# A change to a kernel

A Trainium2 kernel in raw Bass. Each change is traced through the code before it is run; then its result is given, and at the end why.

## The inputs

From the reference program:

~~~python
D_MODEL = 1024
BATCH = 1
SEQ = 512
DEPTH = 1
D_MIX = D_MODEL
HG_HEADS = 4
HG_DK = 128
HG_DV = 128
HG_WIDTH = HG_HEADS * HG_DV
HG_CHUNK = 64
SA_HEADS = 4
SA_HEAD_DIM = 64
SA_WIDTH = SA_HEADS * SA_HEAD_DIM
IDX_HEADS = 8
IDX_DIM = 32
IDX_TOPK_MAX = 256
IDX_TOPK_DIV = 4
Q_BLOCK = 128
CV_WIDTH = D_MIX - HG_WIDTH - SA_WIDTH
CV_WIDTH_FILTER = 31
D_FF = 4 * D_MODEL
N_MOD = 6
EPS = 1e-6
NEG_BIG = -1e30
TINY = 1e-30
IN_SIZES = (
    HG_HEADS * HG_DK,
    HG_HEADS * HG_DK,
    HG_WIDTH,
    HG_WIDTH,
    SA_WIDTH,
    SA_WIDTH,
    SA_WIDTH,
    IDX_HEADS * IDX_DIM,
    IDX_DIM,
    IDX_HEADS,
    2 * CV_WIDTH,
)
D_IN = sum(IN_SIZES)
DEPTH_2 = 2
N_MIXERS = 2
RMS_EPS = 1e-6
LN_EPS = 1e-5
CHUNK = 128
A_WIDTH = 2 * D_MODEL
A_GROUPS = 8
A_GROUP_DIM = A_WIDTH // A_GROUPS
B_WIDTH = 3 * D_MODEL // 2
B_HEADS = 12
B_HEAD_DIM = B_WIDTH // B_HEADS
CONV_WIDTH = 4
RG_C = 8.0
N_A_LAYERS = (DEPTH_2 + 1) // 2
N_B_LAYERS = DEPTH_2 // 2
def setup_inputs(seed=0):
    out = dict(first_inputs(seed))
    for name, value in second_inputs(seed + 1).items():
        if name != "x":
            out[name + "_2"] = value
    return out
def setup_inputs(seed=0):
    import zlib
    import numpy as np
    out = dict(_drawn_inputs(seed))
    spreads = {}
    factors = {'norm_mix_w': 4.0,
     'hg_onorm_w': 6.915,
     'cv_b': 23.832,
     'cv_ln_w': 30.001,
     'cv_ln_b': 64.0,
     'a_ln_w_2': 4.4,
     'a_ln_b_2': 8.0,
     'a_b_s_2': 3.26,
     'b_gate_a_b_2': 62.244,
     'b_gate_x_b_2': 31.39,
     'norm_mlp_w': 6.442}
    for name, (base, spread) in spreads.items():
        noise = np.random.default_rng([zlib.crc32(name.encode()), seed]).standard_normal(out[name].shape)
        drawn = base * np.exp(spread * noise) if base else spread * noise
        out[name] = __import__('jax').numpy.asarray(drawn.astype(out[name].dtype))
    for name, factor in factors.items():
        out[name] = (out[name] * factor).astype(out[name].dtype)
    return out
~~~

## The kernel

This version passes the check below. Parts that the changes do not touch are left out, as marked.

~~~python
from contextlib import ExitStack
import concourse.bass as bass
from concourse import mybir
P = 128
ALU = mybir.AluOpType
ACT = mybir.ActivationFunctionType
F32 = mybir.dt.float32
F32R = mybir.dt.float32r
I32 = mybir.dt.int32
AX_X = mybir.AxisListType.X
TOK = 512
D = 1024
# ... lines 13 to 16 left out
IDX_HEADS, IDX_D = 8, 32
TOPK = 128
CV, TAPS = 256, 31
CVT = CV // P
# ... lines 21 to 23 left out
B_WIDTH, B_HEADS, B_TAPS = 1536, 12, 4
# ... lines 25 to 29 left out
RING = 4
LEAD = 3
# ... lines 32 to 63 left out
U_V = U_FF + 64
U_UG = U_V + 16
U_B = U_UG + 48
U_BOUT = U_B + 2 * B_HEADS
U_END = U_BOUT + 16
H_MIX, H_OMIX, H_FF, H_HID, H_SGU, H_Y, H_RG, H_YB = 0, 8, 16, 24, 56, 64, 80, 88
# ... lines 70 to 74 left out
PARAMS = [
# ... lines 76 to 78 left out
    ("cv_w", 62), ("a_ln_w_2", 16), ("a_ln_b_2", 16), ("b_conv_b_2", 12), ("b_gate_a_b_2", 12), ("pad1", 10),
    ("b_gate_x_b_2", 12), ("b_conv_w_2", 48),
]
PCOL = {}
# ... lines 83 to 87 left out
PAR_DMAS = sum(not n.startswith("pad") for n, _ in PARAMS)
ROUNDS_AT = {6: [(1,)] * 3, 7: [(1,)] * 3, 8: [(1, 2)], 9: [(1, 2)], 10: [(1, 2, 3)], 11: [(1, 2, 3)], 12: [(1, 2, 3)],
# ... lines 90 to 97 stand in the diff
OMIX_ORDER = (6, 7, 4, 5, 0, 1, 2, 3)
OUT_BANKS, SPREAD_BANKS = (3, 1, 3, 1), (0, 1, 2, 3)
W_OUT_BANKS = (4, 5, 6, 7, 0, 1, 2, 3)
V0 = 2
assert PCOL["cv_w"] == P and PCOL["b_gate_x_b_2"] == 2 * P
class Chain:
    def __init__(self, eng, sem):
        self.eng, self.sem, self.n = eng, sem, 0
# ... lines 106 to 109 left out
    def wait(self, value=None):
# ... lines 111 to 114 left out
    def loop(self, i, start, steps, first=0):
        self.n = start + (i - first) * steps if first else start + i * steps
def build(nc, a, out):
    with ExitStack() as ctx:
        def sb(name, shape, dt=F32, where=ctx):
            return where.enter_context(nc.sbuf_tensor(name, shape, dt))
        def sem(name):
            return ctx.enter_context(nc.semaphore(name))
        banks = ctx.enter_context(nc.psum_tensor("banks", [P, 8, TOK], F32))
        xT = sb("xT", [P, KT, TOK])
        h_hi = sb("h_hi", [P, KT, TOK], F32R)
# ... lines 126 to 146 left out
        def pcol(name, n=0, count=1):
            return par[:, PCOL[name] + n:PCOL[name] + n + count]
        mix = ctx.enter_context(ExitStack())
        omix = sb("omix", [P, KT, TOK], F32, mix)
# ... lines 151 to 173 left out
        hpad = sb("hpad", [P, CVT, TAPS - 1 + TOK], F32, dsa)
        cacc = sb("cacc", [P, CVT, TOK], F32, dsa)
# ... lines 176 to 202 left out
        e0 = sb("e0", [P, 2, TOK], F32, sg)
# ... lines 204 to 207 left out
        e1 = sb("e1", [P, 2, TOK], F32, sg)
        e2 = sb("e2", [P, 2, TOK], F32, sg)
# ... lines 210 to 220 left out
        xc, t_r, t_i, t_sg, t_g, t_a, t_s, t_b = [sb(n, [P, 2, TOK], F32, rg) for n in
                                                  ("xc", "t_r", "t_i", "t_sg", "t_g", "t_a", "t_s", "t_b")]
# ... lines 223 to 228 left out
        w_used = sem("w_used")
        evac = sem("evac")
        x_new = sem("x_new")
        h_scaled = sem("h_scaled")
        h_hi_made = sem("h_hi_made")
        h_ready = sem("h_ready")
# ... lines 235 to 240 left out
        c_in, x_in, par_in, consts = sem("c_in"), sem("x_in"), sem("par_in"), sem("consts")
# ... lines 242 to 244 left out
        diag_made, taken_made, bias_made = sem("diag_made"), sem("taken_made"), sem("bias_made")
        l_made, mx_made, e_made = sem("l_made"), sem("mx_made"), sem("e_made")
# ... lines 247 to 252 stand in the diff
        q_made, f_made, g_tanh, g_made = sem("q_made"), sem("f_made"), sem("g_tanh"), sem("g_made")
        far_zero = sem("far_zero")
        lev_made, upd_made, lev_read = sem("lev_made"), sem("upd_made"), sem("lev_read")
# ... lines 256 to 262 stand in the diff
        u_aff, u_gelu, eb_made, s_mixed = sem("u_aff"), sem("u_gelu"), sem("eb_made"), sem("s_mixed")
        tap_made, a1_made, a_made, mult_made = sem("tap_made"), sem("a1_made"), sem("a_made"), sem("mult_made")
        bt_made, scanned = sem("bt_made"), sem("scanned")
        xc0_made = sem("xc0_made")
# ... lines 267 to 269 left out
        v_var, v_root, vh_made, mixed = sem("v_var"), sem("v_root"), sem("vh_made"), sem("mixed")
        u_sq, u_inner, u_tanh, g_sig = sem("u_sq"), sem("u_inner"), sem("u_tanh"), sem("g_sig")
        ug_made, ugp_made, y_out = sem("ug_made"), sem("ugp_made"), sem("y_out")
# ... lines 273 to 279 stand in the diff
        arrival = {item: d for d, item in enumerate(STREAM)}
# ... lines 281 to 284 left out
        def hi_unit(act, u, i=0):
            d = raw_index(u)
            act.wait_ge(raw_in[d % RING], 16 * (d // RING + 1) + 16 * i)
            if u >= RING:
                act.wait_ge(w_used, u - RING + 1 + RING * i)
            src, dst = raw[:, d % RING, :], w_hi[:, u % RING, :]
            if u == 2:
                for s, t in index_parts(src, dst):
                    ins = act.activation(t, s, ACT.Copy)
                ins.then_inc(split_hi, 1)
            else:
                act.activation(dst, src, ACT.Copy).then_inc(split_hi, 1)
        def lo_unit(dve, u, i=0):
            d = raw_index(u)
            dve.wait_ge(split_hi, u + 1 + RING * i)
            src, hi, dst = raw[:, d % RING, :], w_hi[:, u % RING, :].bitcast(F32), w_lo[:, u % RING, :]
            if u == 2:
                for (s, t), (_, h) in zip(index_parts(src, dst), index_parts(src, hi)):
                    ins = dve.tensor_tensor(t, s, h, ALU.subtract)
                ins.then_inc(split_lo, 1)
            else:
                dve.tensor_tensor(dst, src, hi, ALU.subtract).then_inc(split_lo, 1)
# ... lines 307 to 342 left out
            return buf[:, h, k0:k0 + P * (b + 1)]
# ... lines 344 to 349 stand in the diff
            w_in = a["w_in"][0]
            for t in range(TT):
                sp.dma_start(x_tok[:, t, :], a["x"][0, t * P:(t + 1) * P, :]).then_inc(x_in, 16)
            for d, item in enumerate(STREAM):
# ... lines 354 to 362 left out
                if item[0] == "ada":
                    _, g, kt = item
                    src = a["ada_w"][0, kt * P:(kt + 1) * P, g * D:(g + 1) * D]
                elif item[1] >= N_IN:
                    c = (item[1] - N_IN) * P
                    dst = dst.rearrange("p (k n) -> p k n", n=P)
                    src = a["w_out"][0][:, c:c + P].rearrange("(k p) n -> p k n", p=P)
                else:
                    kind = W_IN_UNITS[item[1]]
                    c = kind[1]
                    if kind[0] == "fm":
                        dst = dst.rearrange("p (k n) -> p k n", n=P)
                        src = w_in[:, c:c + P].rearrange("(k p) n -> p k n", p=P)
                    elif kind[0] == "ikw":
                        n = IDX_D + IDX_HEADS
                        dst = dst[:, 0:KT * n].rearrange("p (k n) -> p k n", n=n)
                        src = w_in[:, c:c + n].rearrange("(k p) n -> p k n", p=P)
                    elif kind[0] == "tm4":
                        dst = dst.rearrange("p (k n) -> p k n", n=256)
                        src = w_in[4 * P * kind[2]:4 * P * (kind[2] + 1), c:c + 256].rearrange("(k p) n -> p k n", p=P)
                    else:
                        dst = dst.rearrange("p (k n) -> p k n", n=512)
                        src = w_in[2 * P * kind[2]:2 * P * (kind[2] + 1), c:c + 512].rearrange("(k p) n -> p k n", p=P)
                sp.dma_start(dst, src).then_inc(raw_in[d % RING], 16)
            def stream(base, count, source, gate_tiles=False):
                with sp.Fori(0, count // RING) as i:
                    for j in range(RING):
                        u = base + j
                        sp.wait_ge(split_lo, u - RING + 1 + RING * i)
                        src, n = source(i, j)
# ... lines 393 to 429 left out
        def _(pe):
# ... lines 431 to 559 left out
            def level(l):
# ... lines 561 to 569 left out
                for h in range(HG_HEADS):
                    for c in range(TT):
# ... lines 572 to 577 left out
                        else:
                            for j0 in range(0, P, 2 * b):
                                k0, i0 = c * P + j0, c * P + j0 + b
                                last = pe.matmul(banks[j0:j0 + b, 4 + h, i0:i0 + b], hk[:, h, k0:k0 + b], hq[:, h, i0:i0 + b],
# ... lines 582 to 588 stand in the diff
                last.then_inc(mean_made, 1)
            def conv_var():
                pe.wait_ge(csq_made, CVT)
                pe.wait_ge(cen_made, CVT)
                for t in range(TT):
                    for m in range(CVT):
                        last = pe.matmul(banks[:, 2, t:t + 1], hpad[:, m, t * P:(t + 1) * P], ones_m[:, 1, 0:1],
                                         start=(m == 0), stop=(m == CVT - 1))
# ... lines 597 to 965 left out
        def _(act):
            chain = Chain(act, s_act)
            def plain_wait():
                act.wait_ge(consts, 1)
# ... lines 970 to 1006 left out
            def read_out(u):
# ... lines 1008 to 1022 left out
                if kind[0] == "ikw":
                    act.activation(ikT[0:3 * IDX_D, :], banks[0:3 * IDX_D, UNIT_BANK[u], :], ACT.Copy)
                    act.activation(ikT[3 * IDX_D:, :], banks[0:IDX_D, UNIT_BANK[u], :], ACT.Copy)
                    act.activation(iwT, banks[3 * IDX_D:, UNIT_BANK[u], :], ACT.Copy,
                                   scale=float(IDX_HEADS * IDX_D) ** -0.5).then_inc(evac, 1)
                elif c in (C_IQ, C_IQ + P):
                    act.activation(iqT[:, (c - C_IQ) // P, :], out_, ACT.Copy).then_inc(evac, 1)
                elif c in (C_SQ, C_SQ + P):
                    act.activation(sqT[:, (c - C_SQ) // P, :], out_, ACT.Copy, scale=float(SA_D) ** -0.5).then_inc(evac, 1)
                elif c in (C_SK, C_SK + P):
                    act.activation(skT[:, (c - C_SK) // P, :], out_, ACT.Copy).then_inc(evac, 1)
                elif c >= C_CU:
                    m, gate = (c - C_CU) % CV // P, (c - C_CU) // CV
                    if gate:
                        act.activation(cacc[:, m, :], out_, ACT.Sigmoid).then_inc(evac, 1)
                    else:
                        act.activation(hpad[:, m, TAPS - 1:], out_, ACT.Copy).then_inc(evac, 1)
                elif c < C_HF:
                    h = c // P
                    chain.step(act.activation(hq[:, h, :], out_, ACT.Copy, scale=float(HG_D) ** -0.5))
                    act.activation(hk[:, h, :], out_, ACT.Sigmoid).then_inc(evac, 1)
                elif c < C_HI:
                    h = (c - C_HF) // P
                    act.wait_ge(score_added, 3 * IDX_HEADS)
                    chain.step(act.activation(hf[:, h, :], out_, ACT.Sigmoid))
                    act.wait_ge(q_made, h + 1)
# ... lines 1049 to 1055 stand in the diff
            def relu_scores(g):
                n = P * (2 + g // 2)
                act.wait_ge(s_made, g + 1)
                if g >= 2:
                    act.wait_ge(score_added, 4 * (g - 1))
# ... lines 1061 to 1075 stand in the diff
                for h in range(SA_HEADS):
                    n = N_COL[b] + h
                    act.wait_ge(mx_made, SA_HEADS * b + h + 1)
                    rows = prob_rows(prob, b, h)
                    act.activation(rows, rows, ACT.Exp, bias=col[:, 0, n:n + 1], scale=-1.0, accum_out=col[:, 1, n:n + 1])\
                       .then_inc(e_made, 1)
            def read_turned(b):
# ... lines 1083 to 1085 left out
                if b == 0:
                    act.activation(pT[:, :, 0:P], banks[:, 6, :].rearrange("p (h n) -> p h n", n=P), ACT.Copy)\
# ... lines 1088 to 1091 left out
                else:
                    n = P * (b + 1)
                    act.activation(pT[:, 0:2, 0:n], banks[:, 4:6, 0:n], ACT.Copy)
                    act.activation(pT[:, 2:4, 0:n], banks[:, 6:8, 0:n], ACT.Copy).then_inc(pt_read, 1)
# ... lines 1096 to 1188 left out
            done = 0
# ... lines 1190 to 1204 left out
            def residual(base, count, units, x0, q0=None, leads=True, scaled=False):
                def turn(i, lead, done=0):
                    for j in range(RING):
                        if (lead or j + LEAD < RING) and j >= done:
                            hi_unit(act, base + j + LEAD, i)
                        if (j + 1) % units == 0 and q0 is not None:
                            t, per = j // units, RING // units
                            act.wait_ge(x_new, x0 + t + 1 + per * i)
                            act.wait_ge(sq_added, q0 + t - 1 + per * i)
                            x = xT[:, bass.ds(i * per + t, 1), :].rearrange("p a n -> p (a n)")
                            plain_wait()
                            act.activation(sqb[:, t % 2, :], x, ACT.Square).then_inc(sq_made, 1)
                            if scaled:
                                w = par[:, bass.ds(i * per + (PCOL["final_norm_w"] + t), 1)]
                                act.wait_ge(sq2_added, t + 1 + per * i)
                                plain_wait()
                                act.activation(relu[:, t % 2, :], x, ACT.Square, scale=w).then_inc(sq1_made, 1)
                                plain_wait()
                                act.activation(h_hi[:, bass.ds(i * per + t, 1), :].rearrange("p a n -> p (a n)"), x, ACT.Copy,
                                               scale=scale4[:, bass.ds(i * per + t, 1)]).then_inc(h_hi_made, 1)
# ... lines 1225 to 1266 left out
            def v_spread():
                act.wait_ge(spread_made, 3)
                act.activation(rstd[:, :], banks[:, 0, :], ACT.Copy).then_inc(spread_read, 1)
                act.activation(e2[:, 0, :], banks[:, 1, :], ACT.Copy).then_inc(spread_read, 1)
            for g in range(4):
# ... lines 1272 to 1277 left out
                for k in V_NORMS[g]:
                    act.wait_ge(h_scaled, S_SGU + k + 1)
                    act.activation(n_hi[:, k, :], sqb[:, k % 2, :], ACT.Copy).then_inc(n_hi_made, 1)
                act.wait_ge(w_used, U_V + 4 * g + 4)
                for t in range(TT + 1):
                    n, bank = 4 * g + t, 4 * (1 - g % 2) + t
                    if t < TT:
                        act.activation(vt[:, t, 512 * g:512 * (g + 1)], banks[:, bank, :], ACT.Copy, scale=rs[:, t:t + 1])\
                           .then_inc(v_copied, 1)
                        act.wait_ge(v_stat, V0 + n - 1)
                        act.activation(e0[:, t % 2, :], banks[:, bank, :], ACT.Square, scale=rs[:, t:t + 1]).then_inc(evac, 1)
# ... lines 1289 to 1313 stand in the diff
            act.wait_ge(sp_abs, 1)
            act.activation(spt[:, 1, :], spt[:, 0, :], ACT.Exp, scale=-1.0).then_inc(sp_exp, 1)
            act.wait_ge(pad_zero, 1)
            act.wait_ge(sp_ready, 1)
            def read_x(cc, i):
                act.wait_ge(w_used, U_B + cc + 1 + RING * i)
                plain_wait()
                act.activation(xc[:, cc, :], banks[:, 4 * cc, :], ACT.Identity,
                               bias=par[:, bass.ds(i * 2 + (PCOL["b_conv_b_2"] + cc), 1)],
                               scale=par[:, bass.ds(i * 2 + (PCOL["b_conv_w_2"] + B_HEADS * (B_TAPS - 1) + cc), 1)])\
                   .then_inc(xc0_made, 1)
                act.activation(xbp[:, cc, B_TAPS:], banks[:, 4 * cc, :], ACT.Copy).then_inc(evac, 1)
            def read_gates(cc, i, first):
                act.wait_ge(gates_made, cc + 1 + 2 * i)
                if not first:
                    act.wait_ge(bt_made, cc - 1 + 2 * i)
                plain_wait()
                act.activation(t_r[:, cc, :], banks[:, 4 * cc + 2, :], ACT.Sigmoid,
                               bias=par[:, bass.ds(i * 2 + (PCOL["b_gate_a_b_2"] + cc), 1)]).then_inc(evac, 1)
                plain_wait()
                act.activation(t_i[:, cc, :], banks[:, 4 * cc + 3, :], ACT.Sigmoid,
                               bias=par[:, bass.ds(i * 2 + (PCOL["b_gate_x_b_2"] + cc), 1)]).then_inc(evac, 1)
            def read_g(cc, i):
                act.wait_ge(w_used, U_B + 3 + cc + RING * i)
                act.activation(t_sg[:, cc, :], banks[:, 4 * cc + 1, :], ACT.Tanh, scale=0.5).then_inc(g_sig, 1)
            def decay_curves(i):
                for cc in range(2):
                    act.wait_ge(evac, E_RG + 2 * cc + 4 + 6 * i)
                    plain_wait()
                    act.activation(t_a[:, cc, :], t_r[:, cc, :], ACT.Exp,
                                   scale=spt[:, 1, bass.ds(i * 2 + cc, 1)]).then_inc(ra_made, 1)
                    act.wait_ge(ra_made, cc + 1 + 2 * i)
                    plain_wait()
                    act.activation(t_r[:, cc, :], t_r[:, cc, :], ACT.Tanh,
                                   scale=spt[:, 4, bass.ds(i * 2 + cc, 1)]).then_inc(rt_made, 1)
            def decay_roots(i):
# ... lines 1350 to 1352 left out
                for cc in range(2):
                    act.wait_ge(a1_made, cc + 1 + 2 * i)
                    act.wait_ge(rs_made, cc + 1 + 2 * i)
                    act.activation(t_r[:, cc, :], t_a[:, cc, :], ACT.Identity, bias=ones1[:, 0:1], scale=-1.0).then_inc(a_made, 1)
            def yb_high(cc, i):
                act.wait_ge(yb_out, cc + 1 + 2 * i)
                plain_wait()
                act.activation(yb_hi[:, bass.ds(i * 2 + cc, 1), :].rearrange("p a n -> p (a n)"), t_b[:, cc, :],
                               ACT.Copy).then_inc(h_hi_made, 1)
            def turn(i, first, more):
                hi_unit(act, U_B + 2 + LEAD, i)
                read_gates(0, i, first)
                if not first:
                    for cc in range(2):
                        yb_high(cc, i - 1)
                hi_unit(act, U_B + 3 + LEAD, i)
                read_gates(1, i, first)
                decay_curves(i)
# ... lines 1371 to 1379 stand in the diff
            hi_unit(act, U_B + 1 + LEAD)
            read_x(0, 0)
            read_x(1, 0)
            turn(0, True, True)
            with act.Fori(1, B_HEADS // 2 - 1) as i:
                turn(i, False, True)
            turn(B_HEADS // 2 - 1, False, False)
            for cc in range(2):
                yb_high(cc, B_HEADS // 2 - 1)
# ... lines 1389 to 1393 left out
            for t in range(TT):
                act.wait_ge(fin_turned, 1)
                act.activation(y_tok[:, t, 0:512], banks[:, 2 + t, :], ACT.Copy, scale=rs[:, t:t + 1]).then_inc(y_made, 1)
        @block.vector
        def _(dve):
# ... lines 1399 to 1594 left out
            def conv_centred():
                dve.wait_ge(mean_made, 1)
                for m in range(CVT):
                    dve.tensor_tensor(cacc[:, m, :], cacc[:, m, :], banks[:, 2, :], ALU.subtract).then_inc(cen_made, 1)
            def conv_scaled():
                dve.wait_ge(cspread, 1)
                for m in range(CVT):
                    dve.scalar_tensor_tensor(cacc[:, m, :], cacc[:, m, :], pcol("cv_ln_w", m), banks[:, 2, :], ALU.mult, ALU.mult)\
                       .then_inc(cn_made, 1)
            def conv_out():
                for m in range(CVT):
                    dve.wait_ge(csig_made, m + 1)
                    dve.scalar_tensor_tensor(omix[:, 6 + m, :], cacc[:, m, :], pcol("cv_ln_b", m), hpad[:, m, 0:TOK],
                                             ALU.add, ALU.mult).then_inc(oc_made, 1)
            def omix_lo(n):
                k = OMIX_ORDER[n]
                dve.wait_ge(h_hi_made, H_OMIX + n + 1)
                dve.tensor_tensor(h_lo[:, k, :], omix[:, k, :], h_hi[:, k, :].bitcast(F32), ALU.subtract).then_inc(h_ready, 1)
            def recurrence_scaled(h):
                dve.wait_ge(hspread, h + 1)
# ... lines 1615 to 1620 stand in the diff
                    for n in ADA_AT.get(u, ()):
                        ada_tile(n)
# ... lines 1623 to 1627 left out
                    decay(u - U_HF - 1)
                if U_LEVEL < u <= U_LEVEL + N_LEVELS:
# ... lines 1630 to 1635 stand in the diff
                    softmax_in(0)
                    softmax_in(1)
                if u == U_ATT + 2:
# ... lines 1639 to 1641 left out
                if u == U_ATT + 3:
                    gate(0)
                    softmax_in(2)
                if u == U_ATT + 4:
# ... lines 1646 to 1684 left out
            def residual(base, count, units, x0, q0=None, gate=None, leads=True, scaled=False, last=False, b0=0):
                per = RING // units
                def turn(i, lead, done=0):
                    for j in range(RING):
                        if (lead or j + LEAD < RING) and j >= done:
                            lo_unit(dve, base + j + LEAD, i)
                        if (j + 1) % units == 0:
                            t = j // units
                            dve.wait_ge(w_used, base + j + 1 + RING * i)
                            x = xT[:, bass.ds(i * per + t, 1), :].rearrange("p a n -> p (a n)")
                            if gate is None:
                                ins = dve.tensor_tensor(x, x, banks[:, b0 + t, :], ALU.add)
                            else:
                                ins = dve.scalar_tensor_tensor(x, banks[:, b0 + t, :], mod[:, bass.ds(i * per + (gate + t), 1)],
                                                               x, ALU.mult, ALU.add)
                            ins.then_inc(x_new, 1)
                            if q0 is not None:
                                dve.wait_ge(sq_made, q0 + t + 1 + per * i)
                                dve.wait_ge(sq_added, q0 + t + per * i)
                                dve.tensor_tensor(ssq[:, :], ssq[:, :], sqb[:, t % 2, :], ALU.add).then_inc(sq_added, 1)
                            if last:
                                w = par[:, bass.ds(i * per + (PCOL["norm_f_w_2"] + t), 1)]
                                dve.wait_ge(x_new, x0 + t + 1 + per * i)
                                dve.tensor_scalar(x, x, w, None, ALU.mult).then_inc(fin_scaled, 1)
                            if scaled:
                                dve.wait_ge(sq1_made, t + 1 + per * i)
                                dve.wait_ge(sq2_added, 2 + t + per * i)
                                dve.tensor_tensor(relu2[:, 0, :], relu2[:, 0, :], relu[:, t % 2, :], ALU.add)\
                                   .then_inc(sq2_added, 1)
                                k = bass.ds(i * per + t, 1)
                                dve.wait_ge(h_hi_made, H_SGU + t + 1 + per * i)
                                dve.scalar_tensor_tensor(h_lo[:, k, :].rearrange("p a n -> p (a n)"), x, scale4[:, k],
                                                         h_hi[:, k, :].rearrange("p a n -> p (a n)").bitcast(F32),
                                                         ALU.mult, ALU.subtract).then_inc(h_ready, 1)
# ... lines 1719 to 1808 left out
            for g in range(4):
# ... lines 1810 to 1817 left out
                for t in range(TT + 1):
                    if t < TT:
                        n = 4 * g + t
                        e, v = e0[:, t % 2, :], vt[:, t, 512 * g:512 * (g + 1)]
                        dve.wait_ge(evac, E_V + n + 1)
                        dve.wait_ge(v_copied, n + 1)
                        dve.tensor_scalar(e, e, GELU_C * GELU_A, GELU_C, ALU.mult, ALU.add).then_inc(v_aff, 1)
                        dve.wait_ge(v_aff, n + 1)
                        dve.tensor_tensor(e, e, v, ALU.mult).then_inc(v_inner, 1)
                    if t:
                        n = 4 * g + t - 1
                        e, v = e0[:, (t - 1) % 2, :], vt[:, t - 1, 512 * g:512 * (g + 1)]
                        dve.wait_ge(v_tanh, n + 1)
                        dve.scalar_tensor_tensor(v, e, 1.0, v, ALU.add, ALU.mult).then_inc(v_gelu, 1)
                        dve.wait_ge(v_gelu, n + 1)
                        dve.bn_stats(vst[:, t - 1, g, :], v).then_inc(v_stat, 1)
# ... lines 1834 to 1839 stand in the diff
                for t in range(TT):
                    ins = dve.tensor_scalar(vh[:, cc, t, :], vt[:, t, bass.ds(i * 2 * P + c * P, P)],
                                            vmv[:, t, 0:1], vrs[:, t:t + 1], ALU.subtract, ALU.mult)
                ins.then_inc(vh_made, 1)
# ... lines 1844 to 1853 stand in the diff
                    dve.wait_ge(u_aff, c + 1 + 2 * i)
                    dve.tensor_tensor(e, e, banks[:, 4 * (1 - cc), :], ALU.mult).then_inc(u_inner, 1)
                    dve.scalar_tensor_tensor(eb[:, cc, :], wsum[:, bass.ds(i + 4 * half, 1), :].rearrange("p g t -> p (g t)"),
                                             par[:, bass.ds(i * 2 + (PCOL["a_ln_b_2"] + c), 1)],
                                             bsp[:, bass.ds(i + 4 * half, 1), :].rearrange("p g t -> p (g t)"),
                                             ALU.mult, ALU.add).then_inc(eb_made, 1)
                    lo_unit(dve, u + 1 + LEAD, i)
                    dve.wait_ge(u_tanh, c + 1 + 2 * i)
                    dve.scalar_tensor_tensor(e, e, 1.0, banks[:, 4 * (1 - cc), :], ALU.add, ALU.mult).then_inc(u_gelu, 1)
                    dve.wait_ge(g_sig, c + 1 + 2 * i)
                    dve.tensor_tensor(e1[:, cc, :], e1[:, cc, :], banks[:, 4 * (1 - cc) + 1, :], ALU.mult).then_inc(ug_made, 1)
                    dve.wait_ge(mixed, c + 1 + 2 * i)
                    dve.wait_ge(eb_made, c + 1 + 2 * i)
                    dve.scalar_tensor_tensor(e2[:, cc, :].rearrange("p (n t) -> p n t", t=P),
                                             banks[:, 4 * (1 - cc) + 2, :].rearrange("p (n t) -> p n t", t=P),
                                             lnw2[:, bass.ds(i * 2 + c, 1)],
                                             eb[:, cc, :].unsqueeze(1).broadcast_to([P, TT, P]),
                                             ALU.mult, ALU.add).then_inc(s_mixed, 1)
                    dve.wait_ge(s_mixed, c + 1 + 2 * i)
                    dve.wait_ge(ugp_made, c + 1 + 2 * i)
                    dve.tensor_tensor(e2[:, cc, :], e2[:, cc, :], e, ALU.mult).then_inc(y_out, 1)
                    dve.wait_ge(y_out, c + 1 + 2 * i)
                    dve.wait_ge(h_hi_made, H_Y + c + 1 + 2 * i)
                    k = bass.ds(i * 2 + cc, 1)
# ... lines 1878 to 1891 stand in the diff
            dve.wait_ge(x_new, X_BO)
            chain.link(dve.tensor_scalar(m_, lam, -1.0, 0.0, ALU.mult, ALU.max))
            chain.link(dve.tensor_scalar(s_, lam, 0.0, None, ALU.max))
            dve.tensor_tensor(s_, s_, m_, ALU.add).then_inc(sp_abs, 1)
            normalised(5, H_RG, lambda k: pcol("norm_w_2", KT + k), None)
# ... lines 1897 to 1899 left out
            chain.link(dve.tensor_scalar(s_, e_, 2.0, None, ALU.add))
# ... lines 1901 to 1910 left out
            def conv(cc, i):
                dve.wait_ge(evac, E_RG + cc + 1 + 6 * i)
                dve.wait_ge(xc0_made, cc + 1 + 2 * i)
                for k in range(B_TAPS - 1):
                    w = par[:, bass.ds(i * 2 + (PCOL["b_conv_w_2"] + B_HEADS * k + cc), 1)]
                    if k:
                        dve.wait_ge(tap_made, 2 * cc + k + 4 * i)
                    ins = dve.scalar_tensor_tensor(xc[:, cc, :], xbp[:, cc, 1 + k:1 + k + TOK], w, xc[:, cc, :],
                                                   ALU.mult, ALU.add)
                    ins.then_inc(tap_made if k < B_TAPS - 2 else xc_made, 1)
# ... lines 1921 to 1931 left out
            def recurrence(cc, i):
# ... lines 1933 to 1938 left out
                dve.wait_ge(ix_made, n)
                dve.tensor_tensor(t_b[:, cc, :], t_s[:, cc, :], t_i[:, cc, :], ALU.mult).then_inc(bt_made, 1)
                dve.wait_ge(bt_made, n)
                dve.wait_ge(a_made, n)
                dve.tensor_tensor_scan(t_s[:, cc, :], t_r[:, cc, :], t_b[:, cc, :], 0.0, ALU.mult, ALU.add)\
                   .then_inc(scanned, 1)
                dve.wait_ge(scanned, n)
                dve.wait_ge(gg_made, n)
                dve.tensor_tensor(t_b[:, cc, :], t_s[:, cc, :], t_g[:, cc, :], ALU.mult).then_inc(yb_out, 1)
            def yb_low(cc, i):
                dve.wait_ge(h_hi_made, H_YB + cc + 1 + 2 * i)
                k = bass.ds(i * 2 + cc, 1)
                dve.tensor_tensor(yb_lo[:, k, :].rearrange("p a n -> p (a n)"), t_b[:, cc, :],
# ... lines 1952 to 1958 stand in the diff
                        yb_low(cc, i - 1)
                input_product(0, i)
                lo_unit(dve, U_B + 3 + LEAD, i)
                input_product(1, i)
                one_less_decay(0, i)
                one_less_decay(1, i)
# ... lines 1965 to 1981 stand in the diff
                yb_low(cc, B_HEADS // 2 - 1)
# ... lines 1983 to 1991 left out
        def _(pool):
# ... lines 1993 to 2006 left out
            for name, rows in PARAMS:
                if name.startswith("pad"):
                    continue
                src = a[name]
                if name == "norm_f_w_2" or name == "final_norm_w":
                    src = src.rearrange("(r p) -> r p", p=P)
                elif name in ("cv_w", "b_conv_w_2"):
                    src = src[0].rearrange("k (r p) -> (k r) p", p=P)
                else:
                    src = src.rearrange("l (r p) -> (l r) p", p=P)
# ... lines 2017 to 2035 left out
            chain.step(pool.memset(hpad[:, :, 0:TAPS - 1], 0.0))
# ... lines 2037 to 2039 left out
            def gate_input(m):
                pool.wait_ge(evac, E_UNIT[U_CU + 2 * m + 1])
# ... lines 2042 to 2053 stand in the diff
                pool.affine_select(out=d, in_=d, compare_op=ALU.is_ge, fill=NEG_BIG, base=0,
                                   pattern=[[-1, P]], channel_multiplier=1).then_inc(sem_out, 1)
            done = 0
# ... lines 2057 to 2113 left out
~~~

## The check

Each version is built for the chip and then run in the instruction-level simulator with its race detector on. The run must end, and the outputs must be finite and agree with the reference within bounds. A version can fail by a data race, a semaphore race, a deadlock, NaN or inf, wrong values, a read of memory that it has not written, or a refusal by the build. The simulator fills memory that was never written with NaN and refuses most reads of bytes that still belong to an earlier tile. The race detector takes semaphore waits and drains, with what follows from them, as order. Queue order serves between TensorE's matmuls and transposes, except in the row-tile case below; on another engine it does not order a compute instruction's write after an earlier compute instruction's read, whatever the distance. It also counts as data races, when nothing orders them, two engines on one PSUM bank and 32-partition quadrant, reads included; two matmuls from different row tiles of one tiling mode into one bank and quadrant; and two Pool instructions in which different Q7 cores both read or both write the same 16 partitions, the cores being counted from each operand's start partition. A wait on an engine's compute instruction covers its earlier compute instructions. Most reads of SBUF or PSUM bytes last written under another tensor's name are refused, padding included.

## Change 1, to the kernel above

~~~diff
--- before.py
+++ after.py
@@ -90,8 +90,12 @@
              13: [(1, 2)], 14: [(1, 2)], 15: [(1, 2)], 16: [(1, 2)], 17: [(1, 2)], 18: [(2, 3)], 19: [(2, 3)], 20: [(2, 3)],
              21: [(2, 3), (3,)], 22: [(2, 3), (3,)], 23: [(2, 3), (3,)], 24: [(3,)], 25: [(3,)], 26: [(3,)], 27: [(3,)]}
 assert all(sum(b in r for rs in ROUNDS_AT.values() for r in rs) == TOPK // 8 for b in (1, 2, 3))
-PRODUCTS_AT = {5: 2, 6: 4, 7: 4, 8: 3, 9: 3, 10: 2, 11: 2, 12: 3, 13: 3, 14: 3, 15: 5, 16: 5, 17: 5, 18: 5, 19: 5, 20: 5, 21: 1}
-N_PRODUCTS = CVT * (TAPS - 1)
+THIRD_TAPS = [k for k in range(1, TAPS) if k % 3 == 0]
+SENT_TAPS = [k for k in range(1, TAPS) if k % 3]
+PRODUCTS_AT = {5: 2, 6: 3, 7: 3, 8: 2, 9: 2, 10: 2, 11: 2, 12: 3, 13: 3, 14: 3, 15: 3, 16: 3, 17: 3, 18: 3, 19: 3}
+THIRDS_AT = {6: 3, 7: 3, 8: 2, 9: 2, 16: 2, 17: 2, 18: 2, 19: 2, 20: 2}
+N_PRODUCTS = CVT * len(SENT_TAPS)
+assert sum(THIRDS_AT.values()) == CVT * len(THIRD_TAPS)
 assert sum(PRODUCTS_AT.values()) == N_PRODUCTS
 N_LEVELS, N_NEAR, BLOCK = 8, 6, 32
 U_LEVEL, U_MEAN, U_ATT = 15, 22, 23
@@ -247,6 +251,8 @@
         p_made, p_turned, pt_read = sem("p_made"), sem("p_turned"), sem("pt_read")
         pv_made, ob_made, oc_made, oa_made = sem("pv_made"), sem("ob_made"), sem("oc_made"), sem("oa_made")
         conv_gated, first_tap, weighted, tapped = sem("conv_gated"), sem("first_tap"), sem("weighted"), sem("tapped")
+        even_summed, odd_summed, third_summed = sem("even_summed"), sem("odd_summed"), sem("third_summed")
+        joined = sem("joined")
         mean_made, cen_made, csq_made, var_made = sem("mean_made"), sem("cen_made"), sem("csq_made"), sem("var_made")
         croot_made, crs_made, cspread = sem("croot_made"), sem("crs_made"), sem("cspread")
         cn_made, csig_made = sem("cn_made"), sem("csig_made")
@@ -256,7 +262,7 @@
         kt_turned, kt_made, sp_made, st_made = sem("kt_turned"), sem("kt_made"), sem("sp_made"), sem("st_made")
         o_made, osq_made, og_made = sem("o_made"), sem("osq_made"), sem("og_made")
         om_made, oroot_made, hrs_made, hspread = sem("om_made"), sem("oroot_made"), sem("hrs_made"), sem("hspread")
-        sq1_made, sq1_added, sq2_added = sem("sq1_made"), sem("sq1_added"), sem("sq2_added")
+        sq1_made, sq2_added = sem("sq1_made"), sem("sq2_added")
         rs_ready, y2_made = sem("rs_ready"), sem("y2_made")
         mean2_made, iw_turned, iw_made = sem("mean2_made"), sem("iw_turned"), sem("iw_made")
         ssq_zero, relu_sq, v_gelu, wsum_made = sem("ssq_zero"), sem("relu_sq"), sem("v_gelu"), sem("wsum_made")
@@ -273,7 +279,7 @@
         gw_in, gates_made, xc_made = [sem("gw_in0"), sem("gw_in1")], sem("gates_made"), sem("xc_made")
         sp_abs, sp_exp, sp_ready = sem("sp_abs"), sem("sp_exp"), sem("sp_ready")
         pad_zero, rt_made, ra_made, rs_made = sem("pad_zero"), sem("rt_made"), sem("ra_made"), sem("rs_made")
-        ix_made, gg_made, bt_in, yb_out = sem("ix_made"), sem("gg_made"), sem("bt_in"), sem("yb_out")
+        ix_made, gg_made, yb_out = sem("ix_made"), sem("gg_made"), sem("yb_out")
         fin_scaled, fin_turned, y_made, out_done = sem("fin_scaled"), sem("fin_turned"), sem("y_made"), sem("out_done")
         spread_made, spread_read = sem("spread_made"), sem("spread_read")
         n_made, n_hi_made = sem("n_made"), sem("n_hi_made")
@@ -344,6 +350,14 @@
         N_COL = {0: 0, 1: 4, 2: 0, 3: 4}
         def weighted_tap(n):
             return (sqb[:, 0, :], sqb[:, 1, :], ssq[:, :], rstd[:, :])[n % 4]
+        third, odd = omix[:, 4:6, :], omix[:, 6:8, :]
+        PER_M = len(SENT_TAPS) - 1
+        EVEN_PER_M, ODD_PER_M = (PER_M + 1) // 2, PER_M // 2
+        def sum_of(n):
+            m, j = divmod(n, PER_M)
+            if j % 2:
+                return odd_summed, odd, m * ODD_PER_M + j // 2
+            return even_summed, cacc, m * EVEN_PER_M + j // 2
         block = ctx.enter_context(nc.Block())
         @block.sync
         def _(sp):
@@ -582,7 +596,7 @@
                                                  start=True, stop=True)
                 last.then_inc(lev_made, 1)
             def conv_mean():
-                pe.wait_ge(tapped, N_PRODUCTS)
+                pe.wait_ge(tapped, CVT)
                 pe.wait_ge(evac, E_HI)
                 for m in range(CVT):
                     last = pe.matmul(banks[:, 2, :], ones_m[:, 1, :], cacc[:, m, :], start=(m == 0), stop=(m == CVT - 1))
@@ -1049,7 +1063,7 @@
                     act.activation(hk[:, h, :], out_, ACT.Sigmoid, scale=-1.0).then_inc(evac, 1)
                 else:
                     h = (c - C_HG) // P
-                    act.wait_ge(tapped, N_PRODUCTS)
+                    act.wait_ge(tapped, CVT)
                     if h >= 2:
                         act.wait_ge(g_made, h - 1)
                     act.activation(sqb[:, h % 2, :], out_, ACT.Tanh, scale=0.5).then_inc(g_tanh, 1)
@@ -1061,15 +1075,20 @@
                 for pair in range(2):
                     act.activation((prob, hf)[g % 2][:, 2 * pair:2 * pair + 2, 0:n], banks[:, 4 + 2 * pair:6 + 2 * pair, 0:n], ACT.Relu)\
                        .then_inc(s_read, 1)
-            products = [(m, k) for m in range(CVT) for k in range(1, TAPS)]
             def product(n):
-                m, k = products[n]
-                if k == 1:
+                m, j = divmod(n, len(SENT_TAPS))
+                k = SENT_TAPS[j]
+                if j == 0:
                     act.wait_ge(conv_gated, m + 1)
                     act.activation(cacc[:, m, :], hpad[:, m, 0:TOK], ACT.Identity, bias=pcol("cv_b", m), scale=pcol("cv_w", m))\
                        .then_inc(first_tap, 1)
+                    act.activation(odd[:, m, :], hpad[:, m, k:k + TOK], ACT.Copy, scale=pcol("cv_w", CVT * k + m))\
+                       .then_inc(first_tap, 1)
+                    return
+                n = m * PER_M + j - 1
                 if n >= 4:
-                    act.wait_ge(tapped, n - 3)
+                    summed, _, o = sum_of(n - 4)
+                    act.wait_ge(summed, 16 * (o + 1))
                 act.activation(weighted_tap(n), hpad[:, m, k:k + TOK], ACT.Copy, scale=pcol("cv_w", CVT * k + m))\
                    .then_inc(weighted, 1)
             def exps(b):
@@ -1289,25 +1308,37 @@
                     if t:
                         act.wait_ge(v_inner, n)
                         act.activation(e0[:, (t - 1) % 2, :], e0[:, (t - 1) % 2, :], ACT.Tanh).then_inc(v_tanh, 1)
+            def u_square(cc, i, half):
+                c = 8 * half + cc
+                act.wait_ge(w_used, U_UG + 24 * half + 2 * cc + 1 + RING * i)
+                act.wait_ge(h_ready, H_Y + c - 1 + 2 * i)
+                act.activation(e0[:, cc, :], banks[:, 4 * (1 - cc), :], ACT.Square).then_inc(u_sq, 1)
+            hi_unit(act, U_UG + LEAD)
+            act.wait_ge(v_gelu, 15)
+            u_square(0, 0, 0)
             act.wait_ge(v_var, TT)
             act.activation(vrs[:, :], vmv[:, :, 1], ACT.Sqrt, bias=eps_c[:, 1:2]).then_inc(v_root, 1)
             for half in range(2):
-                with act.Fori(0, 4) as i:
+                def chunk(cc, i, first=False):
+                    u, c = U_UG + 24 * half + 2 * cc, 8 * half + cc
+                    if not first:
+                        hi_unit(act, u + LEAD, i)
+                        u_square(cc, i, half)
+                    act.wait_ge(u_inner, c + 1 + 2 * i)
+                    act.activation(e0[:, cc, :], e0[:, cc, :], ACT.Tanh).then_inc(u_tanh, 1)
+                    hi_unit(act, u + 1 + LEAD, i)
+                    act.wait_ge(w_used, u + 2 + RING * i)
+                    act.activation(e1[:, cc, :], banks[:, 4 * (1 - cc) + 1, :], ACT.Sigmoid).then_inc(g_sig, 1)
+                    act.wait_ge(y_out, c + 1 + 2 * i)
+                    plain_wait()
+                    act.activation(h_hi[:, bass.ds(i * 2 + cc, 1), :].rearrange("p a n -> p (a n)"), e2[:, cc, :],
+                                   ACT.Copy).then_inc(h_hi_made, 1)
+                if half == 0:
+                    chunk(0, 0, True)
+                    chunk(1, 0)
+                with act.Fori(1 - half, 4) as i:
                     for cc in range(2):
-                        u, c = U_UG + 24 * half + 2 * cc, 8 * half + cc
-                        hi_unit(act, u + LEAD, i)
-                        act.wait_ge(w_used, u + 1 + RING * i)
-                        act.wait_ge(h_ready, H_Y + c - 1 + 2 * i)
-                        act.activation(e0[:, cc, :], banks[:, 4 * (1 - cc), :], ACT.Square).then_inc(u_sq, 1)
-                        act.wait_ge(u_inner, c + 1 + 2 * i)
-                        act.activation(e0[:, cc, :], e0[:, cc, :], ACT.Tanh).then_inc(u_tanh, 1)
-                        hi_unit(act, u + 1 + LEAD, i)
-                        act.wait_ge(w_used, u + 2 + RING * i)
-                        act.activation(e1[:, cc, :], banks[:, 4 * (1 - cc) + 1, :], ACT.Sigmoid).then_inc(g_sig, 1)
-                        act.wait_ge(y_out, c + 1 + 2 * i)
-                        plain_wait()
-                        act.activation(h_hi[:, bass.ds(i * 2 + cc, 1), :].rearrange("p a n -> p (a n)"), e2[:, cc, :],
-                                       ACT.Copy).then_inc(h_hi_made, 1)
+                        chunk(cc, i)
                 residual(U_UG + 24 * half + 16, KT, 1, X_AO + KT * half, Q_AO if half else None)
             root(5)
             shifted(S_RG, None)
@@ -1371,9 +1402,12 @@
                 read_g(0, i)
                 hi_unit(act, U_B + 4 + LEAD, i)
                 read_g(1, i)
+                if first:
+                    read_x(0, i + 1)
                 decay_roots(i)
+                if more and not first:
+                    read_x(0, i + 1)
                 if more:
-                    read_x(0, i + 1)
                     hi_unit(act, U_B + 5 + LEAD, i)
                     read_x(1, i + 1)
             hi_unit(act, U_B + LEAD)
@@ -1615,6 +1649,23 @@
                 dve.wait_ge(o_made, HG_HEADS)
                 dve.scalar_tensor_tensor(omix[:, h, :], hk[:, h, :], hon[:, h:h + 1], banks[:, SPREAD_BANKS[h], :],
                                          ALU.mult, ALU.mult).then_inc(oa_made, 1)
+            def third_tap(n):
+                m, j = divmod(n, len(THIRD_TAPS))
+                k = THIRD_TAPS[j]
+                src, w = hpad[:, m, k:k + TOK], pcol("cv_w", CVT * k + m)
+                if j == 0:
+                    dve.wait_ge(conv_gated, m + 1)
+                    dve.tensor_scalar(third[:, m, :], src, w, None, ALU.mult).then_inc(third_summed, 1)
+                else:
+                    dve.wait_ge(third_summed, n)
+                    dve.scalar_tensor_tensor(third[:, m, :], src, w, third[:, m, :], ALU.mult, ALU.add).then_inc(third_summed, 1)
+            def join(m):
+                dve.wait_ge(odd_summed, 16 * ODD_PER_M * (m + 1))
+                dve.wait_ge(third_summed, len(THIRD_TAPS) * (m + 1))
+                dve.tensor_tensor(third[:, m, :], third[:, m, :], odd[:, m, :], ALU.add).then_inc(joined, 1)
+                dve.wait_ge(joined, m + 1)
+                dve.wait_ge(even_summed, 16 * EVEN_PER_M * (m + 1))
+                dve.tensor_tensor(cacc[:, m, :], cacc[:, m, :], third[:, m, :], ALU.add).then_inc(tapped, 1)
             def slot(u):
                 lo_unit(dve, u + LEAD)
                 if u < U_ATT:
@@ -1630,6 +1681,11 @@
                     level(u - U_LEVEL - 1)
                 for r in ROUNDS_AT.get(u, ()):
                     top_round(r)
+                done = sum(c for v, c in THIRDS_AT.items() if v < u)
+                for n in range(done, done + THIRDS_AT.get(u, 0)):
+                    third_tap(n)
+                if u in (U_ATT - 5, U_ATT - 1):
+                    join((u - U_ATT + 5) // 4)
                 if u == U_ATT:
                     conv_centred()
                 if u == U_ATT + 1:
@@ -1834,6 +1890,7 @@
             dve.wait_ge(v_stat, V0 + 16)
             for t in range(TT):
                 dve.bn_aggr(vmv[:, t, :], vst[:, t, :, :].rearrange("p a n -> p (a n)")).then_inc(v_var, 1)
+            lo_unit(dve, U_UG + LEAD)
             dve.wait_ge(v_root, 1)
             chain.link(dve.reciprocal(vrs[:, :], vrs[:, :]))
             def values(cc, c, i):
@@ -1844,10 +1901,14 @@
             values(0, 0, 0)
             values(1, 1, 0)
             for half in range(2):
-                def chunk(cc, i, ahead):
+                def chunk(cc, i, first, ahead):
                     u, c = U_UG + 24 * half + 2 * cc, 8 * half + cc
                     dve.wait_ge(h_ready, H_Y + c - 1 + 2 * i)
-                    lo_unit(dve, u + LEAD, i)
+                    if not first:
+                        lo_unit(dve, u + LEAD, i)
+                        if ahead:
+                            dve.wait_ge(mixed, c + 2 * i)
+                            values(1 - cc, c + 1, i)
                     e = e0[:, cc, :]
                     dve.wait_ge(u_sq, c + 1 + 2 * i)
                     dve.tensor_scalar(e, e, GELU_C * GELU_A, GELU_C, ALU.mult, ALU.add).then_inc(u_aff, 1)
@@ -1878,14 +1939,15 @@
                     dve.tensor_tensor(h_lo[:, k, :].rearrange("p a n -> p (a n)"), e2[:, cc, :],
                                       h_hi[:, k, :].rearrange("p a n -> p (a n)").bitcast(F32),
                                       ALU.subtract).then_inc(h_ready, 1)
-                    if ahead:
-                        values(cc, c + 2, i)
-                with dve.Fori(0, 4 - half) as i:
+                if half == 0:
+                    chunk(0, 0, True, True)
+                    chunk(1, 0, False, True)
+                with dve.Fori(1 - half, 4 - half) as i:
                     for cc in range(2):
-                        chunk(cc, i, True)
+                        chunk(cc, i, False, True)
                 if half == 1:
-                    for cc in range(2):
-                        chunk(cc, 3, False)
+                    chunk(0, 3, False, True)
+                    chunk(1, 3, False, False)
                 residual(U_UG + 24 * half + 16, KT, 1, X_AO + KT * half, Q_AO if half else None, b0=4)
             lam = pcol("b_lambda_2", 0, B_HEADS)
             s_, e_, m_, q_, o_ = (spt[:, k, :] for k in range(5))
@@ -1952,7 +2014,8 @@
                                   yb_hi[:, k, :].rearrange("p a n -> p (a n)").bitcast(F32),
                                   ALU.subtract).then_inc(h_ready, 1)
             def turn(i, first, more):
-                conv(1, i)
+                if first or more != "second":
+                    conv(1, i)
                 lo_unit(dve, U_B + 2 + LEAD, i)
                 if not first:
                     for cc in range(2):
@@ -1965,17 +2028,23 @@
                 gate(0, i)
                 lo_unit(dve, U_B + 4 + LEAD, i)
                 gate(1, i)
+                if first:
+                    conv(0, i + 1)
                 recurrence(0, i)
-                if more:
+                if more and not first:
                     conv(0, i + 1)
+                if first:
+                    lo_unit(dve, U_B + 5 + LEAD, i)
+                    conv(1, i + 1)
                 recurrence(1, i)
-                if more:
+                if more and not first:
                     lo_unit(dve, U_B + 5 + LEAD, i)
             lo_unit(dve, U_B + LEAD)
             lo_unit(dve, U_B + 1 + LEAD)
             conv(0, 0)
             turn(0, True, True)
-            with dve.Fori(1, B_HEADS // 2 - 1) as i:
+            turn(1, False, "second")
+            with dve.Fori(2, B_HEADS // 2 - 1) as i:
                 turn(i, False, True)
             turn(B_HEADS // 2 - 1, False, False)
             for cc in range(2):
@@ -2042,12 +2111,16 @@
                 g = hpad[:, m, TAPS - 1:]
                 pool.tensor_tensor(g, g, cacc[:, m, :], ALU.mult).then_inc(conv_gated, 1)
             def add_product(n):
-                m = n // (TAPS - 1)
-                pool.wait_ge(first_tap, m + 1)
+                m, j = divmod(n, len(SENT_TAPS))
+                if j == 0:
+                    return
+                n = m * PER_M + j - 1
+                summed, into, o = sum_of(n)
+                pool.wait_ge(first_tap, 2 * m + 2)
                 pool.wait_ge(weighted, n + 1)
-                if n:
-                    pool.wait_ge(tapped, n)
-                pool.tensor_tensor(cacc[:, m, :], cacc[:, m, :], weighted_tap(n), ALU.add).then_inc(tapped, 1)
+                if o:
+                    pool.wait_ge(summed, 16 * o)
+                pool.dma_start(into[:, m, :], weighted_tap(n), accum_op=ALU.add).then_inc(summed, 16)
             def mask_diagonal(b, made, have, sem_out):
                 pool.wait_ge(made, have)
                 d = score[b][:, b * P:(b + 1) * P]
~~~

### Trace

1. Hunks in order.
   - Tap tables: taps split into 20 sent and 10 third taps per `m`.
   - Semaphores: `even_summed`, `odd_summed`, `third_summed`, `joined` are new. `sq1_added`, `bt_in` go.
   - `third` = omix 4:6, `odd` = omix 6:8, and `sum_of`.
   - PE and scalar: `tapped` target becomes 2.
   - Scalar `product`: writes `cacc`, `odd`, and four weighted buffers.
   - Scalar SGU: `u_square(0,0,0)` and one `hi_unit` move ahead of the root. Chunk 0 is peeled.
   - Scalar RG: `read_x(0, 1)` moves before `decay_roots` in the first turn.
   - Vector: `third_tap` and `join` in slots. `lo_unit(U_UG + LEAD)` moves ahead of the root. `values` moves into the next chunk. `conv` moves in RG turns 0 and 1.
   - Pool: adds become accumulating DMAs.

2. Counts. The sent taps per `m` are 20, so N_PRODUCTS = 40. PRODUCTS_AT gives 2+3+3+2+2+2+2 = 16 through slot 11, plus 8×3 = 24, which is 40. THIRDS_AT gives 10 + 10 = 20. Both asserts hold. PER_M = 19, with 10 even and 9 odd sums per `m`.

3. Do two DMAs share a semaphore in flight? Even DMA `o` waits for `16 * o`, so its predecessor has fully landed; odd is the same. For n=0 this is even o=0, n=1 odd 0, n=18 even 9, n=19 (m=1, j=0) even 10. The full multiple of 16 means landed, as the Trainium skill's DMA page states. An accumulate beside another access of the same bytes is unsafe there, and these waits keep them apart. Accumulation belongs to the GpSimd queue, and fp32 to fp32 is no cast.

4. Buffer reuse: product n=4 rewrites sqb[0] after `summed >= 16 * (o + 1)` for n=0, so even 16. The last, n=37, waits for n=33: m=1, j=14, even o=17, value 288. `first_tap >= 2 * m + 2` covers both seeds, so neither `odd` nor `cacc` is accumulated onto unwritten bytes.

5. Third taps: m=0 runs in slots 6 to 9, m=1 in 16 to 20. Tap n=11 waits for `third_summed` 11. Each `m` starts behind `conv_gated`, whose Pool instruction follows the pad memset. `join(0)` is at slot 18, where 22 products were reached by slot 13; `join(1)` is at 22, after the last product (19) and third (20). It waits for odd 288, third 20, even 320. Its `tapped` increments let PE read `cacc`; `conv_out` rewrites omix 6:8 only behind the mean chain. The writer of omix 4:6 is left out. PE's exact position of `conv_mean` in slot 22 is left out too; the printed waits form no cycle.

6. Does the early square race with the V stage? `e0[:, 0, :]` is last used at n=14 (t=2), whose vector read ends with `v_gelu` 15, and that is the value awaited. Bank 4 is ready by `w_used >= U_UG + 1`, and the last V group reads banks 0 to 3. For e0[1], `v_var >= TT` comes after the n=15 reads. The vector side gets `split_hi` before its early `lo_unit`. PE's text around U_UG is left out, and nothing printed makes it need the root.

7. `values`: initially c=0 and 1. chunk(1,0) waits `mixed` 1 and writes c=2 into slot 0. i=1, cc=0 waits 2 and writes index 3 into slot 1. The last of half 0 waits 7 and writes index 8; half 1 at i=3, cc=0 writes 15 and then chunk(1,3) writes none. `vh_made` stays in order, and each slot's previous mix is finished.

8. RG trip counts. Turn 0 does conv(0,1) and conv(1,1). Turn 1, `"second"`, skips conv(1,1) and does conv(0,2). Turn 2 does conv(1,2). Each tile is convolved once. conv(0,1) waits `xc0_made` 3, which comes from the scalar `read_x(0, 1)`, now before `decay_roots`, so no cycle. conv(1,1) waits for 4, after `decay_roots`, whose `a1_made` the vector engine has already issued.

9. What orders the moved `read_x(0, 1)` after readers of `xc[:, 0, :]`? It waits for `w_used >= U_B + 5` and, in `plain_wait()`, for `consts`, then writes `xc[:, 0, :]`. The vector turn calls `input_product(0, 0)`, which by name and by its result in `t_i` multiplies the sigmoid by the convolved `xc`; its body is left out. It runs after scalar's `read_gates(0, 0)`. Before the change, `read_x` followed `decay_roots`, whose `a1_made` waits, from the vector's later `one_less_decay`, covered that read.

10. Search for another cover in the new order:
   - `read_gates(1,0)` waits `gates_made` 2. That follows conv(1,0), which precedes `input_product(0, 0)` on the vector queue, so it covers only the PE and conv reads.
   - `decay_curves` waits on `evac` and `ra_made`, both the scalar engine's own.
   - `read_g` waits on `w_used` U_B+3 and U_B+4.
   - `hi_unit(U_B + 7)` waits on raw data whose load needs `split_lo` U_B+4, meaning lo unit U_B+3, split before turn 0.
   - Unit U_B+4 needs `split_lo` U_B+5, also split before turn 0, and bank 0, which only the scalar engine reads.
   The first vector increment after the product is lo unit U_B+6, and none of these needs it. PE's text is left out, so an extra wait there cannot be excluded, though no bank or operand calls for one.

11. The xbp buffer is safe: conv(0,0) read it before `xc_made` and `gates_made`. The fault is `xc[:, 0, :]` alone: a vector read and a scalar write left unordered in turn 0, even if the usual timing puts the read first. Later turns keep `decay_roots` in front.

12. Weighing: the convolution split and SGU reorder close on printed waits. The RG move discards the `a1_made` cover. The forecast is a data race on xc tile 0, with doubt only from the hidden `input_product` body and PE waits.

Verdict before the run: it fails with a data race (chance of passing: 30 in 100).

### Result

The version failed with a data race.

~~~text
RaceCondition: Single-core race (core 0)
WRITE(xc) without proper synchronization with prior op READ(xc) which is DVE instruction #1037, but this WRITE is only synchronized with DVE instructions through #1035.
Prior Instruction I-9080 : DVE TensorScalarPtr wait:S[evac]>=77 out=[dt.float32@t_i_set:[[1024, 128], [1, 512]]] in=[dt.float32@t_i_set:[[1024, 128], [1, 512]], -0.5, dt.float32@xc_set:[[1024, 128], [1, 512]]] op0=AluOpType.mult reverse0=False op1=AluOpType.mult reverse1=False apply_transpose=False is_tensor_scalar_addr=False is_scalar_tensor_tensor=True is_tensor_tensor_scan=False negate_second_output=False  update:S[ix_made]++1
Current Instruction I-6407 : ACT Activation wait:S[consts]>=1 out=[dt.float32@xc_set:[[1024, 128], [1, 512]]] in=[dt.float32@banks_set:[[4096, 128], [1, 512]], dt.float32@par_set+224:[[384, 128], [1, 1]], dt.float32@par_set+306:[[384, 128], [1, 1]], 0] func=ActivationFunctionType.Identity  update:S[xc0_made]++1
~~~

## Trying a fix

Step 9 found it: DVE #1037, cover through #1035, is the `ix_made` product; the ACT write of `xc` must wait for `ix_made` 1. Likewise `conv(0, i + 1)` before `recurrence(0, i)` leaves `read_gates(0, 1)`, behind `bt_made` 1, unordered after the scan's `t_r` read; `scanned` orders it.

~~~diff
--- before.py
+++ after.py
@@ -1358,5 +1358,5 @@
                 act.wait_ge(gates_made, cc + 1 + 2 * i)
                 if not first:
-                    act.wait_ge(bt_made, cc - 1 + 2 * i)
+                    act.wait_ge(scanned, cc - 1 + 2 * i)
                 plain_wait()
                 act.activation(t_r[:, cc, :], banks[:, 4 * cc + 2, :], ACT.Sigmoid,
@@ -1404,4 +1404,5 @@
                 read_g(1, i)
                 if first:
+                    act.wait_ge(ix_made, 1)
                     read_x(0, i + 1)
                 decay_roots(i)
~~~

The first product raises `ix_made` to 1 before the vector engine needs `read_x(0, 1)`, so that wait closes the race without a cycle. Scan counts match the old `bt_made` counts, and each scan follows its `bt_made` wait, so `t_i` stays covered. The scan of turn 0 needs nothing from turn 1. The left-out PE text and the left-out bodies of turn 0 could still hide another lost order; that risk is modest. Chance of passing: 85 in 100.

The patched version passed the check.

The run confirms that with both waits the check finds no fault; it was not run on a chip. The patch cures the `xc` race. The `scanned` hunk was not tested alone, and "unordered" in the cause was stated without the left-out PE text, so that second race is likely rather than shown. The early `read_x` stays; what is given up is its freedom to run ahead of the first input product.

## Why change 1 failed

The deciding rule is the check's own: a write needs a wait that covers an earlier read on another engine, whatever the usual timing. Before the change the `a1_made` waits in `decay_roots`, met after both input products, gave that cover. The Trainium skill's architecture overview says the engines run in parallel and unsynchronized access to the same memory is a real hazard, so a chip has the race too, though usual timing may hide it.

The trace in hindsight. Steps 9 and 10 decided it and reached the real cause. The result settles the doubt about hidden `input_product` and PE waits for `xc`. Step 11 claims too much: "The fault is `xc[:, 0, :]` alone". In turn 0 `conv(0, i + 1)` moved before `recurrence(0, i)`, so `gates_made` 3 no longer covers the scan's read of `t_r[:, 0, :]`. `read_gates(0, 1)` waits for `bt_made` 1, which precedes that scan, then overwrites `t_r`. That second race is likely: no run showed it, and it rests on unseen PE waits. The patched version closes it by waiting for `scanned` 1. `read_gates(1, 1)` is covered by `yb_high(1, 0)`, which waits for `yb_out` 2. Steps 5, 6, 9 and 10 rested partly on left-out lines.

To carry over. When a producer is moved earlier in a software-pipelined turn, list every buffer it or its successors overwrite and recheck which wait covered each old reader.
